# A change to a kernel

A Trainium2 kernel in raw Bass. Each change is traced through the code before it is run; then its result is given, and at the end why.

## The inputs

From the reference program:

~~~python
D_MODEL = 1024
BATCH = 1
SEQ = 256
DEPTH = 1
D_MIX = D_MODEL
N_MIXERS = 4
GROUP_W = D_MIX // N_MIXERS
HEAD_DIM = 64
N_HEADS_GROUP = GROUP_W // HEAD_DIM
QK_SCALE = HEAD_DIM ** -0.5
POOL_WINDOWS = (2, 4, 8, 16)
POOL_CH = GROUP_W // len(POOL_WINDOWS)
MAX_WINDOW = 16
RWKV_DECAY_LORA = 64
RWKV_A_LORA = 64
RWKV_GATE_LORA = 128
RWKV_COLS = 3 * GROUP_W + RWKV_DECAY_LORA + RWKV_A_LORA + RWKV_GATE_LORA
RWKV_GN_EPS = 64e-5
GLA_GATE_LORA = 16
GLA_GATE_TAU = 16.0
GLA_COLS = 4 * GROUP_W + GLA_GATE_LORA
CHUNK = 64
D_IN = GROUP_W + 4 * GROUP_W + RWKV_COLS + GLA_COLS
D_FF = 2816
NORM_EPS = 1e-6
GATE_FLOOR = 1e-30
DEPTH_2 = 2
GRID_W = 64
NA_HEADS = 16
NA_HEAD_DIM = D_MODEL // NA_HEADS
NA_WIN_H = 8
NA_WIN_W = 16
MLA_HEADS = 16
MLA_Q_LORA = D_MODEL // 4
MLA_KV_LORA = D_MODEL // 8
MLA_NOPE = 64
MLA_ROPE = 32
MLA_V = 64
ROPE_THETA = 10000.0
Q_BLOCK = 128
FFN_DIM = 2816
N_EXPERTS = 8
TOP_K = 2
EXPERT_DIM = 1792
_drawn_inputs = setup_inputs
def setup_inputs(seed=0):
    out = dict(first_inputs(seed))
    for name, value in second_inputs(seed + 1).items():
        if name != "x":
            out[name + "_2"] = value
    return out
def setup_inputs(seed=0):
    import zlib
    import numpy as np
    out = dict(_drawn_inputs(seed))
    spreads = {}
    factors = {'pool_b': 6.183,
     'rwkv_k_k': 3.78,
     'rwkv_ln_b': 8.0,
     'na_rpb_2': 4.934,
     'mla_q_norm_2': 8.0,
     'mla_kv_norm_2': 8.0,
     'final_norm_2': 5.563}
    for name, (base, spread) in spreads.items():
        noise = np.random.default_rng([zlib.crc32(name.encode()), seed]).standard_normal(out[name].shape)
        drawn = base * np.exp(spread * noise) if base else spread * noise
        out[name] = __import__('jax').numpy.asarray(drawn.astype(out[name].dtype))
    for name, factor in factors.items():
        out[name] = (out[name] * factor).astype(out[name].dtype)
    return out
~~~

## The kernel

This version passes the check below. Parts that the changes do not touch are left out, as marked.

~~~python
from itertools import zip_longest
from contextlib import ExitStack
import numpy as np
import concourse.bass as bass
from concourse import mybir
F32 = mybir.dt.float32
F32R = mybir.dt.float32r
BF16 = mybir.dt.bfloat16
U32 = mybir.dt.uint32
ALU = mybir.AluOpType
ACT = mybir.ActivationFunctionType
AX_X = mybir.AxisListType.X
P = 128
T = 256
D = 1024
KT = D // P
NB = T // P
CW = 256
CHUNK = KT * CW
# ... lines 20 to 25 stand in the diff
MH = G // HD
RCHUNK = 64
NCH = T // RCHUNK
MIX_TILES = 26
GLA_LORA = 16
ADA_W = 384
ADA_UNITS = 2 * 6 * D // ADA_W
MODS = 6 * KT
AH = 16
GRID = 64
ROWS = T // GRID
WIN_H, WIN_W = 8, 16
QL, ROPE, QH = 256, 32, 96
EPS = 1e-6
# ... lines 40 to 42 left out
VECTORS = [
# ... lines 44 to 47 left out
    ("mla_q_norm_2", GT), ("mla_kv_norm_2", 1), ("final_norm_2", KT),
]
NVEC = sum(n for _, n in VECTORS)
# ... lines 51 to 53 left out
def shape_constants():
    s, t = np.arange(P)[:, None], np.arange(P)[None, :]
    main = {"ident": s == t, "ones": np.ones((P, P)), "headsum": s // HD == t // HD}
    same = s // RCHUNK == t // RCHUNK
    main["before"] = same & (s < t)
    main["upto"] = same & (s <= t)
    main["after"] = same & (s > t)
    for m in (1, 2, 4, 8, 16, 32, 64):
        pair = (s // (2 * m) == t // (2 * m)) & (s // m % 2 == 0) & (t // m % 2 == 1)
        main[f"level{m}"] = pair
        if m < RCHUNK:
            main[f"levelT{m}"] = pair.T
    w = np.array([2, 4, 8, 16])[(np.arange(GT)[None, :] * 2 + np.arange(P)[:, None] // 64)]
    count = np.minimum(np.arange(T)[None, None, :] + 1, w[:, :, None])
# ... lines 68 to 73 stand in the diff
    attn = {"window": np.where((k >= first) & (k < first + WIN_W), 0.0, NEG)}
    n = ROPE // 4
    inv = (np.float32(10000.0) ** (-np.arange(n, dtype=np.float32) / np.float32(n))).astype(np.float32)
    pos = np.arange(T)
    ang = np.concatenate([(pos // GRID).astype(np.float32)[:, None] * inv,
                          (pos % GRID).astype(np.float32)[:, None] * inv], axis=-1).astype(np.float32)
    cos, sin = np.ones((P, T)), np.zeros((P, T))
    cos[HD:QH] = np.repeat(np.cos(ang), 2, axis=1).T
    sin[HD:QH] = np.repeat(np.sin(ang), 2, axis=1).T
    turn = np.zeros((P, P))
    for i in range(ROPE // 2):
        a, b = HD + 2 * i, HD + 2 * i + 1
        turn[b, a], turn[a, b] = -1.0, 1.0
    place, placeturn = np.zeros((P, P)), np.zeros((P, P))
    for i in range(ROPE):
        place[i, HD + i] = 1.0
        placeturn[i] = turn[HD + i]
    attn |= {"cos": cos, "sin": sin, "turn": turn, "place": place, "placeturn": placeturn}
    def pack(parts):
        at, where = 0, {}
        for name, a in parts.items():
            where[name] = (at, a.shape[1])
            at += a.shape[1]
        return np.ascontiguousarray(np.concatenate([a.astype(np.float32) for a in parts.values()], 1)), where
    return pack(main), pack(attn)
class Lane:
    def __init__(self, sem):
        self.sem, self.n, self.queue, self.seen = sem, 0, [], {}
    def mark(self):
        return (self.sem, self.n)
    def wait(self, *marks):
        for m in marks:
            if m is None:
                continue
            sem, value = m
            if value > 0 and self.seen.get(sem.name, 0) < value:
                self.seen[sem.name] = value
                self.queue.append(lambda e, s=sem, v=value: e.wait_ge(s, v))
    def step(self, make, *after):
        self.wait(*after)
        self.n += 1
        self.queue.append(lambda e: make(e).then_inc(self.sem, 1))
        return self.mark()
    def plain(self, make):
        self.queue.append(make)
    def loop(self, first, end, body):
        def run(e):
            with e.Fori(first, end) as i:
                body(e, i)
        if end - first > 1:
            self.queue.append(run)
        elif end > first:
            self.queue.append(lambda e: body(e, first))
def build_program(nc, a, out):
    (_, MAIN), (_, ATT) = shape_constants()
    stack = ExitStack()
    with stack:
        def sb(name, shape, dt=F32, ctx=stack):
            return ctx.enter_context(nc.sbuf_tensor("sb_" + name, shape, dt))
        def sem(name):
            return stack.enter_context(nc.semaphore(name))
        bank = [stack.enter_context(nc.psum_tensor(f"bank{i}", [P, 512], F32)) for i in range(8)]
        pe, act, dve, pool, sp = (Lane(sem("done_" + n)) for n in ("pe", "act", "dve", "pool", "sp"))
        raw = [sb(f"raw{s}", [P, CHUNK]) for s in range(3)]
        whi = [sb(f"whi{s}", [P, CHUNK], F32R) for s in range(3)]
        wlo = [sb(f"wlo{s}", [P, CHUNK], F32R) for s in range(3)]
        x = sb("x", [P, KT, T])
        xn = sb("xn", [P, KT, T])
# ... lines 142 to 144 left out
        hhi = sb("hhi", [P, 2, T], F32R)
        hlo = sb("hlo", [P, 2, T], F32R)
        sil = sb("sil", [P, 2, T])
        ada_raw = sb("ada_raw", [P, KT, ADA_W])
# ... lines 149 to 153 left out
        rstd = sb("rstd", [P, 2, T])
# ... lines 155 to 157 left out
        def C(name, p0=0, p1=P):
            at, n = MAIN[name]
            return cst[p0:p1, at:at + n]
        def V(name, i=0, p0=0, p1=P):
            return vec[p0:p1, VEC[name] + i:VEC[name] + i + 1]
        ident, ones = C("ident"), C("ones")
        def dma(lane, dst, src, name, *after):
            s = sem("in_" + name)
            lane.wait(*after)
            lane.queue.append(lambda e: e.dma_start(dst, src).then_inc(s, 16))
            return (s, 16)
        scratch_free = [[]]
        def meet():
            marks = [l.mark() for l in (pe, act, dve, pool)]
            scratch_free[0] = marks
            for l in (pe, act, dve, pool):
                l.wait(*marks)
# ... lines 175 to 178 left out
        for l in (pe, act, dve, pool):
            l.wait(got_vec, got_cst)
        m_zero = pool.step(lambda e: e.memset(zero[:, :], 0.0))
        m_cact = act.step(lambda e: e.activation(cact[:, :], vec[:, VEC["c_2"]:VEC["c_2"] + KT], ACT.Silu), got_vec)
        dve.wait(m_cact)
        pe.wait(m_zero)
        m_eps = pool.step(lambda e: e.memset(epss[:, 0:1], EPS))
        act.wait(pool.step(lambda e: e.memset(epss[:, 1:2], GN_EPS)), m_eps)
        s_raw = [sem(f"raw_landed{s}") for s in range(3)]
        s_hi = [sem(f"high_ready{s}") for s in range(3)]
        s_lo = [sem(f"low_ready{s}") for s in range(3)]
        s_used = [sem(f"weights_used{s}") for s in range(3)]
        uses = [0, 0, 0]
        turn = [0]
        split_ahead = []
        for s in range(3):
            pe.plain(lambda e, s=s: e.sem_inc(s_used[s], 1))
            act.plain(lambda e, s=s: e.sem_inc(s_hi[s], 1))
            dve.plain(lambda e, s=s: e.sem_inc(s_lo[s], 1))
        def load(e, s, n, src):
            e.wait_ge(s_lo[s], n + 1)
            e.dma_start(raw[s][:, :], src).then_inc(s_raw[s], 16)
        def high(e, s, n):
            e.wait_ge(s_raw[s], 16 * n + 16)
            e.wait_ge(s_used[s], n + 1)
            e.activation(whi[s][:, :], raw[s][:, :], ACT.Copy).then_inc(s_hi[s], 1)
        def low(e, s, n):
            e.wait_ge(s_hi[s], n + 2)
            e.tensor_tensor(wlo[s][:, :], raw[s][:, :], whi[s][:, :], ALU.subtract).then_inc(s_lo[s], 1)
        def fetch(src):
            if split_ahead and src is not None and split_ahead[0][2] is src:
                s, nth, _ = split_ahead.pop(0)
# ... lines 211 to 213 left out
        def fetch_now(src):
            s = turn[0]
            nth = uses[s]
# ... lines 217 to 225 left out
        def product(e, dst, w, x_parts, first, last, skip=False):
            (wh, wl), (xh, xl) = w, x_parts
            e.matmul(dst, wh, xh, start=first, stop=False, skip_group_check=skip)
            e.matmul(dst, wh, xl, start=False, stop=False, skip_group_check=skip)
            return e.matmul(dst, wl, xh, start=False, stop=last, skip_group_check=skip)
        def wtile(s, at):
            return whi[s][:, at:at + P], wlo[s][:, at:at + P]
        def square_sum(src, tiles, dst, *after):
            marks = []
            buf = lambda k: (sil if k % 4 < 2 else sq)[:, k % 2, :]
            for k in range(tiles):
                mine = (after[k],) if len(after) == tiles else after
                m = act.step(lambda e, k=k: e.activation(buf(k), src(k), ACT.Square),
                             *mine, marks[k - 4] if k >= 4 else None)
                marks.append(pe.step(lambda e, k=k: e.matmul(dst, ones, buf(k),
                                                             start=k == 0, stop=k == tiles - 1), m))
            return marks[-1]
        def inv_root(dst, src, scale, eps, *after):
            bias = epss[:, 0:1] if eps == EPS else epss[:, 1:2]
            m = act.step(lambda e: e.activation(dst, src, ACT.Sqrt, bias=bias, scale=scale), *after)
            return dve.step(lambda e: e.reciprocal(dst, dst), m)
        def norm(gain, shift, after, *also):
            act.wait(*also)
            dve.wait(*also)
            m = square_sum(lambda k: x[:, k, :], KT, bank[6][:, 0:T], *after)
            m_r = inv_root(rstd[:, 0, :], bank[6][:, 0:T], 1.0 / D, EPS, m)
            parts, mh = [], []
# ... lines 253 to 267 left out
        def split_xn(m):
            parts = []
            for k in range(0, KT, 2):
                mh = act.step(lambda e, k=k: e.activation(xhi[:, k:k + 2, :], xn[:, k:k + 2, :], ACT.Copy),
                              *(m[k:k + 2] if isinstance(m, list) else (m,)))
                ml = dve.step(lambda e, k=k: e.tensor_tensor(xlo[:, k:k + 2, :], xn[:, k:k + 2, :],
# ... lines 274 to 276 left out
        s_silu, s_mult, s_hhi, s_hlo = sem("silu_done"), sem("mult_done"), sem("h_high"), sem("h_low")
        s_ada_raw, s_ada, s_chain, s_adr = sem("ada_landed"), sem("ada_partial"), sem("ada_chain"), sem("ada_summed")
        s_ctmp = sem("h_before_weighting")
        for l, s in ((pe, s_adr), (dve, s_ada), (act, s_silu), (dve, s_mult), (dve, s_hlo)):
            l.plain(lambda e, s=s: e.sem_inc(s, 1))
        units_before = [0]
        GATE, UP, MODP = bank[4], bank[5], bank[7]
        def ffn(w, n, ada_first, ada_n, weight, parts, free, following, ada_after=None):
# ... lines 285 to 288 left out
            C_ = turn[0]
            b0 = {A_: na, B_: nb, C_: uses[C_]}
# ... lines 291 to 297 left out
            def sp_ada(e, j):
                e.wait_ge(s_ada, ada_first + j + 1)
                e.dma_start(ada_raw[:, :, :], a["ada"][ada_first + j]).then_inc(s_ada_raw, 16)
            def sp_down(e, j):
                load(e, C_, b0[C_] + j, w[j, 2])
            def a_hhi(e, j):
                e.wait_ge(s_mult, u0 + j + 2)
                e.wait_ge(s_used[C_], b0[C_] + j + 1)
                e.activation(hhi[:, :, :], h[:, :, :], ACT.Copy).then_inc(s_hhi, 1)
            def a_silu(e, j):
                e.wait_ge(s_used[A_], b0[A_] + j + 2)
                e.wait_ge(s_mult, u0 + j + 1)
                e.activation(sil[:, :, :], GATE[:, :], ACT.Silu).then_inc(s_silu, 1)
            def v_hlo(e, j):
                e.wait_ge(s_hhi, u0 + j + 1)
                e.tensor_tensor(hlo[:, :, :], h[:, :, :], hhi[:, :, :], ALU.subtract).then_inc(s_hlo, 1)
            def v_mult(e, j):
                e.wait_ge(s_used[B_], b0[B_] + j + 2)
                e.wait_ge(s_hlo, u0 + j + 1)
                e.wait_ge(s_silu, u0 + j + 2)
                if weight is None:
                    e.tensor_tensor(h[:, :, :], sil[:, :, :], UP[:, :], ALU.mult).then_inc(s_mult, 1)
                else:
                    e.tensor_tensor(h[:, :, :], sil[:, :, :], UP[:, :], ALU.mult).then_inc(s_ctmp, 1)
                    e.wait_ge(s_ctmp, j + 1)
                    e.tensor_tensor(h[:, :, :], h[:, :, :], weight(j), ALU.mult).then_inc(s_mult, 1)
            def v_ada(e, j):
# ... lines 325 to 327 left out
                e.tensor_scalar(ada_acc[:, :], ada_raw[:, 0, :], cact[:, 0:1], None, ALU.mult).then_inc(s_chain, 1)
                for k in range(1, KT):
                    e.wait_ge(s_chain, c0 + k)
                    e.scalar_tensor_tensor(ada_acc[:, :], ada_raw[:, k, :], cact[:, k:k + 1], ada_acc[:, :],
                                           ALU.mult, ALU.add).then_inc(s_ada if k == KT - 1 else s_chain, 1)
# ... lines 333 to 338 left out
            def p_gate(e, j, s, dst, free_sem, parts=None):
                e.wait_ge(s_lo[s], b0[s] + j + 2)
                e.wait_ge(free_sem, u0 + j + 1)
                for m in range(CW // P):
                    for k in range(KT):
                        if parts is not None and m == 0:
                            e.wait_ge(*parts[k])
                        l = product(e, dst[:, m * T:(m + 1) * T], wtile(s, k * CW + m * P),
                                    (xhi[:, k, :], xlo[:, k, :]), k == 0, k == KT - 1)
                l.then_inc(s_used[s], 1)
            def p_down(e, j):
                e.wait_ge(s_lo[C_], b0[C_] + j + 2)
                e.wait_ge(s_hlo, u0 + j + 2)
                for m in range(KT):
                    for k in range(2):
                        l = product(e, bank[m // 2][:, (m % 2) * T:(m % 2 + 1) * T],
                                    wtile(C_, k * D + m * P), (hhi[:, k, :], hlo[:, k, :]),
                                    False, False, skip=True)
                l.then_inc(s_used[C_], 1)
# ... lines 358 to 386 left out
            sp.wait(ada_after)
# ... lines 388 to 411 left out
            pe.wait(*free)
# ... lines 413 to 426 left out
        def linear(chunks, evac, parts, following):
            marks, done, slots = [], [], []
            n = len(chunks)
            def run(e, s, form, dst, first):
                for m in range(2):
                    for k in range(KT):
                        if first and m == 0:
                            e.wait_ge(*parts[k])
                        if form == "channels":
                            o = dst[:, m * T:(m + 1) * T]
                            l = product(e, o, wtile(s, k * CW + m * P), (xhi[:, k, :], xlo[:, k, :]),
                                        k == 0, k == KT - 1)
                        else:
                            o = dst[:, m * CW:(m + 1) * CW]
                            wh, wl = (z[s][:, k * CW:(k + 1) * CW] for z in (whi, wlo))
                            xh, xl = (z[:, k, m * P:(m + 1) * P] for z in (xhi, xlo))
                            l = product(e, o, (xh, xl), (wh, wl), k == 0, k == KT - 1)
                l.then_inc(s_used[s], 1)
            for c, (src, form) in enumerate(chunks):
                s, nth = fetch(src)
                slots.append(s)
                pe.wait((s_lo[s], nth + 2), marks[c - 3] if c >= 3 else None)
# ... lines 449 to 453 left out
            for c in range(max(n - 2, 0), n):
                marks.append(evac(c, bank[4 + slots[c]], done[c]))
            return marks
        def add_half(m):
            r = []
            for b in range(4):
                r += 2 * [dve.step(lambda e, b=b: e.scalar_tensor_tensor(
                    x[:, 2 * b:2 * b + 2, :], bank[b][:, :].rearrange("p (k t) -> p k t", k=2), 0.5,
                    x[:, 2 * b:2 * b + 2, :], ALU.mult, ALU.add), m)]
            return r
        def add_gated(gate, m):
            return [dve.step(lambda e, k=k: e.scalar_tensor_tensor(
                x[:, k, :], bank[k // 2][:, (k % 2) * T:(k % 2 + 1) * T], gate(k), x[:, k, :],
                ALU.mult, ALU.add), m) for k in range(KT)]
        def add_chunks(gate):
            def evac(c, b, m):
                r = None
                for i in range(2):
                    k = 2 * c + i
                    src = b[:, i * T:(i + 1) * T]
                    if gate is None:
                        r = dve.step(lambda e, k=k, src=src: e.tensor_tensor(x[:, k, :], src, x[:, k, :], ALU.add), m)
                    else:
                        r = dve.step(lambda e, k=k, src=src: e.scalar_tensor_tensor(
# ... lines 478 to 483 stand in the diff
                  for n in ("w_in", "w_out", "na_qk", "na_v", "na_o", "mla_o")}
        env |= {"first": first, "chunks": chunks}
        ahead(*first["ffn1"])
        m = norm(lambda k: V("norm_ffn1", k), None, [got_x])
        m = ffn(a["ffn1"], FFN_UNITS, 0, FFN_UNITS, None, m, [], chunks["w_in"][:2])
        mx = add_half(m)
        m = norm(lambda k: V("norm_mix", k), None, mx)
        mx = token_mixer(env, m)
        m = norm(lambda k: V("norm_ffn2", k), None, mx)
        m = ffn(a["ffn2"], FFN_UNITS, FFN_UNITS, FFN_UNITS, None, m, [], chunks["na_qk"][:2], mx[-1])
        mx = add_half(m)
        mm = square_sum(lambda k: x[:, k, :], KT, bank[6][:, 0:T], *mx)
        mm = inv_root(rstd[:, 0, :], bank[6][:, 0:T], 1.0 / D, EPS, mm)
        mx = [dve.step(lambda e, k=k: e.scalar_tensor_tensor(x[:, k, :], x[:, k, :], V("norm_final", k),
                                                             rstd[:, 0, :], ALU.mult, ALU.mult), mm)
              for k in range(KT)]
        def take_mod(layer, pieces):
            b = VEC["b_ada_2"] + layer * MODS
            mt = dve.step(lambda e: e.tensor_tensor(mod[:, layer, :], MODP[:, layer * MODS:(layer + 1) * MODS],
                                                    vec[:, b:b + MODS], ALU.add), (s_adr, pieces + 1))
            for part in (1, 4):
                sl = mod[:, layer, part * KT:(part + 1) * KT]
                mt = dve.step(lambda e, sl=sl: e.tensor_scalar_add(sl, sl, 1.0), mt)
            return mt
        def M(layer, part):
            return lambda k: mod[:, layer, part * KT + k:part * KT + k + 1]
        mt = take_mod(0, 2 * FFN_UNITS)
        m = norm(M(0, 1), M(0, 0), mx, mt)
        mx = neighbourhood(env, M(0, 2), m)
        m = norm(M(0, 4), M(0, 3), mx)
        m = ffn(a["ffn3"], FFN_UNITS, 2 * FFN_UNITS, ADA_UNITS - 2 * FFN_UNITS, None, m, [], chunks["mla_o"][:2])
        mx = add_gated(M(0, 5), m)
        mt = take_mod(1, ADA_UNITS)
        m = norm(M(1, 1), M(1, 0), mx, mt)
# ... lines 518 to 538 stand in the diff
                def run(e, lane=lane):
                    for item in lane.queue:
                        item(e)
                attach(run)
def token_mixer(env, m_in):
    a, sb, bank, pe, act, dve, pool = (env[n] for n in ("a", "sb", "bank", "pe", "act", "dve", "pool"))
    C, V, ident, ones, dma, meet = (env[n] for n in ("C", "V", "ident", "ones", "dma", "meet"))
    linear, square_sum, inv_root, rstd, y = (env[n] for n in ("linear", "square_sum", "inv_root", "rstd", "xn"))
    with ExitStack() as outer:
        p = sb("p", [P, MIX_TILES, T], ctx=outer)
        tok = sb("tok", [P, NB, T], ctx=outer)
        lora = sb("lora", [P, 2, G], ctx=outer)
        g2 = sb("g2", [P, G], ctx=outer)
        gw2 = sb("gw2", [GLA_LORA, G], ctx=outer)
# ... lines 553 to 557 left out
        w_lora = [dma(pool, lora[0:64, 0, :], a["rwkv_w2"], "rwkv_w2", m_z),
                  dma(pool, lora[64:128, 1, :], a["rwkv_a2"], "rwkv_a2", m_z),
                  dma(pool, g2[:, :], a["rwkv_g2"], "rwkv_g2"),
                  dma(pool, gw2[:, :], a["gla_w2"], "gla_w2"),
                  dma(pool, wga[:, :, :], a["w_in_ga"], "w_in_ga")]
        w_pool = [dma(pool, wp[i % 2 * 64:i % 2 * 64 + 64, i // 2, i % 2 * 64:i % 2 * 64 + 64],
                      a["pool_w"][i], f"pool_w{i}", m_zp) for i in range(4)]
        def evac(c, b, m):
            dst = p[:, 2 * c:2 * c + 2, :]
# ... lines 567 to 577 left out
        for l in (pe, act, dve, pool):
            l.wait(*ready, *w_lora, *w_pool)
# ... lines 580 to 603 left out
        with ExitStack() as c1:
# ... lines 605 to 613 left out
            for i, w in enumerate((1, 2, 4, 8)):
                nxt = 1 + i % 2 if i < 2 else (1 if i == 2 else 2)
                src, dst = wb[cur], wb[nxt]
                m = TT(pool, dst[:, :, pad:], src[:, :, pad:], src[:, :, pad - w:pad - w + T], ALU.add, m, m1, m2, *takes)
                tile, half = i // 2, i % 2 * 64
# ... lines 619 to 629 left out
        def gated_attention(q, k, g, vt, dst, *after):
# ... lines 631 to 638 left out
            def decay(n):
# ... lines 640 to 647 left out
                lo, hi = (lambda z: v3(z)[:, :, 0:w]), (lambda z: v3(z)[:, :, w:2 * w])
# ... lines 649 to 659 left out
            def pairs(n):
                w, qz = levels[n], qpad[n % 2]
                lhs, *wait = ready[n]
                for ti in range(GT):
                    bk = bank[2 * (n % 2) + ti]
                    for blk in range(NB if w < P else 1):
                        tb = blk if w < P else 1
                        m = MM(bk[:, blk * T:(blk + 1) * T], lhs[:, ti * T + blk * P:ti * T + (blk + 1) * P],
                               qz[:, :, ti, tb * P:(tb + 1) * P], True, True, *wait, copied.get(n - 2))
                read[n] = m
            def collect(n):
                w = levels[n]
                for ti in range(GT):
                    bk = bank[2 * (n % 2) + ti]
# ... lines 674 to 684 left out
            last = len(levels) - 1
# ... lines 686 to 694 left out
            for hh in range(MH):
# ... lines 696 to 699 left out
                mo = MM(bank[5][hp:hp + HD, ti * T + P:(ti + 1) * T], lh(1), sc[:, hh, 2, :], False, True, ms)
            return AC(dst, bank[5][:, :].rearrange("p (k t) -> p k t", k=2), ACT.Copy, mo)
        unit = outer.enter_context(env["nc"].sbuf_tensor("sb_unit", [P, T], F32))
        dve.wait(pool.step(lambda e: e.memset(unit[:, :], 1.0)))
        gate = sb("gate", [P, GT, T], ctx=outer)
# ... lines 705 to 714 left out
        ex = [sb(f"ex{i}", [P, GT * T], ctx=gat) for i in range(2)]
# ... lines 716 to 719 left out
        dve.wait(m)
        pe.wait(m)
# ... lines 722 to 724 left out
        m1 = dve.step(lambda e: e.reciprocal(lbs[:, 2:4], lbs[:, 0:2]), m0)
        m1 = TT(dve, lbs[:, 0:2], lbs[:, 0:2], lbs[:, 2:4], ALU.mult, m1)
        m1 = TT(dve, lbs[:, 4:6], lbs[:, 0:2], lbs[:, 0:2], ALU.subtract, m1)
# ... lines 728 to 734 left out
        m1 = TS(dve, gate[:, :, :], hf, 1e-30, None, ALU.max, None, mf)
# ... lines 736 to 738 left out
        mo = gated_attention(hq, hf, gate[:, :, :], hi_, hq, mq, mk, mg)
# ... lines 740 to 761 left out
        mo = gated_attention(gq, gk, gate[:, :, :], gv, gq, mq, mg)
# ... lines 763 to 768 left out
        with ExitStack() as c3:
# ... lines 770 to 793 left out
            for i in range(GT):
                mc = dve.step(lambda e, i=i: e.tensor_tensor_scan(cum[:, i, :], C("chunkkeep"), gate[:, i, :], 0.0,
# ... lines 796 to 827 left out
            end = c4[:, :, RCHUNK - 1:RCHUNK].broadcast_to([P, GT * NCH, RCHUNK])
# ... lines 829 to 845 left out
            flat = lambda z: z.rearrange("p k t -> p (k t)").rearrange("p (n t) -> p n t", t=P)
# ... lines 847 to 858 left out
            def tile_stages(ti):
# ... lines 860 to 925 left out
                for c in (0, 2, 1):
                    if c == 1:
                        pe.wait(m2)
# ... lines 929 to 978 left out
    step, n = ap.ap[-1]
    return bass.AP(tensor=ap.tensor, offset=ap.offset + step * (n - 1), ap=[*ap.ap[:-1], [-step, n]])
def attend(env, ctx, tag, scores, values, scale, bias, m_ready, order=None):
    sb, bank, pe, act, dve, pool = (env[n] for n in ("sb", "bank", "pe", "act", "dve", "pool"))
    ident, y = env["ident"], env["xn"]
    s = [env["h"], env["sil"], sb(f"s2_{tag}", [P, NB, T], ctx=ctx)]
    pt = [env["rstd"], sb(f"pt_{tag}", [P, NB, T], ctx=ctx)]
    mx = sb(f"mx_{tag}", [P, AH, 4], ctx=ctx)
    m_exp, m_nrm, m_pv, m_tr, m_out = {}, {}, {}, {}, {}
    m_sread, m_tread = {}, {}
    def softmax(i):
        sb_, bk = s[i % 3], bank[i % 2]
# ... lines 991 to 1002 left out
        m1 = dve.step(lambda e: e.tensor_scalar(mx[:, i, 0:2], mx[:, i, 0:2], -scale, None, ALU.mult), m1)
# ... lines 1004 to 1015 left out
    def transposed(i):
        bk = bank[2 + i % 2]
# ... lines 1018 to 1025 left out
    def weigh(i):
        hp, bk = i % 2 * HD, bank[4 + i // 2 % 2]
# ... lines 1028 to 1031 left out
        if i % 2:
            dst, src = y[:, i // 2, :], bk[:, 0:T]
            if order is not None:
                dst, src = order(dst), src.rearrange("p (r c) -> p r c", c=GRID)
# ... lines 1036 to 1044 left out
def neighbourhood(env, gate, m_in):
    a, sb, bank, act, dve, pool = (env[n] for n in ("a", "sb", "bank", "act", "dve", "pool"))
    dma, meet, linear = (env[n] for n in ("dma", "meet", "linear"))
    assert ROWS <= WIN_H
    (_, _), (_, att) = shape_constants()
    with ExitStack() as ctx:
# ... lines 1051 to 1072 left out
        def evac_qk(c, b, m):
            dst = (q if c < 4 else k)[:, 2 * (c % 4):2 * (c % 4) + 2, :]
            src = b[:, :].rearrange("p (k t) -> p k t", k=2)
            if c < 4:
                dst, src = backwards(dst.rearrange("p k (r c) -> p (k r) c", c=GRID)), \
                    src.rearrange("p k (r c) -> p (k r) c", c=GRID)
            return dve.step(lambda e: e.tensor_scalar(dst, src, QK_SCALE if c < 4 else 1.0, None, ALU.mult), m)
        def evac_v(c, b, m):
            dst = v[:, :, c * CW:(c + 1) * CW]
            return act.step(lambda e: e.activation(dst, b[:, :].rearrange("p (b n) -> p b n", b=NB), ACT.Copy), m)
        ch = env["chunks"]
        m1 = linear([(w, "channels") for w in ch["na_qk"]] + [(w, "tokens") for w in ch["na_v"]],
                    lambda c, b, m: evac_qk(c, b, m) if c < 8 else evac_v(c - 8, b, m), m_in, ch["na_o"][:2])
# ... lines 1086 to 1096 left out
def latent(env, gate, m_in):
    a, sb, bank, pe, act, dve, pool = (env[n] for n in ("a", "sb", "bank", "pe", "act", "dve", "pool"))
    dma, meet, linear, V, y = (env[n] for n in ("dma", "meet", "linear", "V", "xn"))
    square_sum, inv_root, rstd = (env[n] for n in ("square_sum", "inv_root", "rstd"))
    (_, _), (_, att) = shape_constants()
    with ExitStack() as ctx:
# ... lines 1103 to 1129 left out
        for l in (pe, dve, act, pool):
            l.wait(*got)
# ... lines 1132 to 1145 left out
        m1 = dve.step(lambda e: e.tensor_tensor(kr[rp, :], bank[2][rp, 0:T], A("cos", None, HD, QH), ALU.mult), m)
        m2 = dve.step(lambda e: e.tensor_tensor(k[rp, 0, :], bank[2][rp, T:2 * T], A("sin", None, HD, QH), ALU.mult), m)
        m1 = dve.step(lambda e: e.tensor_tensor(kr[rp, :], kr[rp, :], k[rp, 0, :], ALU.add), m1, m2)
# ... lines 1149 to 1152 left out
        for b in range(NB):
            for hf in range(2):
                bk = bank[4 + hf]
# ... lines 1156 to 1196 left out
def router(env, ctx, m_in):
    a, sb, bank, pe, act, dve, pool = (env[n] for n in ("a", "sb", "bank", "pe", "act", "dve", "pool"))
    dma, meet, C, ident, xn = (env[n] for n in ("dma", "meet", "C", "ident", "xn"))
    E = EXPERTS
    marks = env["scratch_free"][0]
    comb = sb("comb", [P, E, T], ctx=ctx)
    wr = sb("wr", [P, KT, E], ctx=ctx)
    pr = sb("pr", [P, NB, E], ctx=ctx)
    st = sb("rst", [P, NB], ctx=ctx)
# ... lines 1206 to 1216 left out
    m = dve.step(lambda e: e.reduce_max(st[:, :], pr[:, :, :], AX_X), m)
    m = TT(pr[:, :, :], pr[:, :, :], wide(st[:, :]), ALU.subtract, m)
    m = act.step(lambda e: e.activation(pr[:, :, :], pr[:, :, :], ACT.Exp), m)
    def normalise(m):
        m = dve.step(lambda e: e.reduce_sum(st[:, :], pr[:, :, :], AX_X), m)
        m = dve.step(lambda e: e.reciprocal(st[:, :], st[:, :]), m)
        return TT(pr[:, :, :], pr[:, :, :], wide(st[:, :]), ALU.mult, m)
    m = normalise(m)
    for b in range(NB):
        other = pr[:, b, :].rearrange("p (n j) -> p n j", n=1).broadcast_to([P, E, E])
        own = pr[:, b, :].rearrange("p (j n) -> p j n", n=1).broadcast_to([P, E, E])
        m1 = TT(gt[:, b], other, own, ALU.is_gt, m)
        m2 = TT(eq[:, b], other, own, ALU.is_equal, m)
        m2 = TT(eq[:, b], eq[:, b], C("earlier").rearrange("p (e j) -> p e j", e=E), ALU.mult, m2)
        m3 = TT(gt[:, b], gt[:, b], eq[:, b], ALU.add, m1, m2)
        m4 = dve.step(lambda e, b=b: e.reduce_sum(eq[:, b, 0, :], gt[:, b], AX_X), m3)
        m5 = dve.step(lambda e, b=b: e.tensor_scalar(eq[:, b, 0, :], eq[:, b, 0, :], 1.5, None, ALU.is_lt), m4)
        ml = TT(pr[:, b, :], pr[:, b, :], eq[:, b, 0, :], ALU.mult, m5)
    m = normalise(ml)
    for i in range(E):
        bk = bank[1 + i // 2 % 4]
        for b in range(NB):
            mm = pe.step(lambda e, i=i, b=b, bk=bk: e.matmul(
                bk[:, (i % 2) * T + b * P:(i % 2) * T + (b + 1) * P],
                pr[:, b, i:i + 1].broadcast_to([P, P]), ident, start=True, stop=True), m)
# ... lines 1242 to 1249 stand in the diff
    f = w_out.shape[0]
    down = w_out.reshape(f // CW, 2, P, D).transpose(0, 2, 1, 3).reshape(-1, P, CHUNK)
    return np.stack([column_chunks(w_in[:, :f]), column_chunks(w_in[:, f:]), down], axis=1)
def layout(inp):
    g = {k: np.asarray(v) for k, v in inp.items()}
    (main, _), (att, _) = shape_constants()
    tiles = lambda w: w.reshape(-1, P, w.shape[-1]).transpose(1, 0, 2)
    vec = np.concatenate([g[n].reshape(-1, P).T for n, _ in VECTORS], axis=1)
    w_in = g["w_in"][0]
    qkv = g["na_w_qkv_2"][0]
    ada = g["w_ada_2"].reshape(2, KT, P, 6 * D // ADA_W, ADA_W).transpose(0, 3, 2, 1, 4)
    moe_in, moe_out = g["moe_w_gu_2"][0], g["moe_w_down_2"][0]
    return {
        "x": tiles(g["x"][0].T), "vec": vec, "cst": main, "att": att,
# ... lines 1264 to 1266 left out
        "moe": np.concatenate([ffn_chunks(moe_in[e], moe_out[e]) for e in range(EXPERTS)]),
# ... lines 1268 to 1272 left out
        "na_qk": column_chunks(qkv[:, :2 * D]), "na_v": column_chunks(qkv[:, 2 * D:]),
# ... lines 1274 to 1277 left out
        "router": tiles(g["moe_w_router_2"][0]),
# ... lines 1279 to 1291 left out
~~~

## The check

Each version is built for the chip and then run in the instruction-level simulator with its race detector on. The run must end, and the outputs must be finite and agree with the reference within bounds. A version can fail by a data race, a semaphore race, a deadlock, NaN or inf, wrong values, a read of memory that it has not written, or a refusal by the build. The simulator fills memory that was never written with NaN and refuses most reads of bytes that still belong to an earlier tile.

## Change 1, to the kernel above

~~~diff
--- before.py
+++ after.py
@@ -20,6 +20,7 @@
 FFN_UNITS = 2816 // CW
 EXPERTS = 8
 EXPERT_UNITS = 1792 // CW
+SLOTS = P
 G = 256
 GT = G // P
 HD = 64
@@ -68,6 +69,7 @@
     main["invcount"] = (np.float32(1) / count.astype(np.float32)).reshape(P, GT * T)
     e = np.arange(EXPERTS)
     main["earlier"] = np.broadcast_to((e[None, :] < e[:, None]).reshape(1, -1), (P, EXPERTS * EXPERTS))
+    main["slot"] = s + 1.0
     main["chunkkeep"] = np.broadcast_to((np.arange(T) % RCHUNK != 0)[None, :], (P, T))
     q, k = GRID - 1 - np.arange(P)[:, None] % GRID, np.arange(GRID)[None, :]
     first = np.clip(q - WIN_W // 2, 0, GRID - WIN_W)
@@ -478,6 +480,46 @@
                             x[:, k, :], src, gate(k), x[:, k, :], ALU.mult, ALU.add), m)
                 return r
             return evac
+        s_stored = {k: sem(f"stored{k}") for k in (3, 7)}
+        def store(k, m):
+            sp.wait(m)
+            sp.plain(lambda e: e.dma_start(out[:, k - 3:k + 1, :], xn[:, k - 3:k + 1, :]).then_inc(s_stored[k], 16))
+            return (s_stored[k], 16)
+        def finish(mx):
+            mm = square_sum(lambda k: x[:, k, :], KT, bank[4][:, 0:T], *mx)
+            mm = inv_root(rstd[:, 0, :], bank[4][:, 0:T], 1.0 / D, EPS, mm)
+            stored = []
+            for k in range(KT):
+                m = dve.step(lambda e, k=k: e.scalar_tensor_tensor(xn[:, k, :], x[:, k, :], V("final_norm_2", k),
+                                                                   rstd[:, 0, :], ALU.mult, ALU.mult), mm)
+                if k % 4 == 3:
+                    stored.append(store(k, m))
+            sp.wait(*stored)
+        def fork(flag, m_flag, fits, general):
+            lanes = (sp, act, dve, pe, pool)
+            for l in lanes:
+                l.wait(m_flag)
+            counters = (uses, turn, split_ahead, units_before)
+            kept = [list(z) for z in counters]
+            base = [(l.n, dict(l.seen), l.queue) for l in lanes]
+            ways = []
+            for way in (fits, general):
+                for z, was in zip(counters, kept):
+                    z[:] = was
+                for l, (n, seen, _) in zip(lanes, base):
+                    l.n, l.seen, l.queue = n, dict(seen), []
+                way()
+                ways.append([l.queue for l in lanes])
+            for i, (l, (_, _, before)) in enumerate(zip(lanes, base)):
+                def run(e, i=i):
+                    over = e.value_load(flag[0:1, 0:1], min_val=0, max_val=1)
+                    with e.If(over < 1):
+                        for item in ways[0][i]:
+                            item(e)
+                    with e.If(over > 0):
+                        for item in ways[1][i]:
+                            item(e)
+                l.queue = before + [run]
         env = dict(locals())
         first = {n: (a[n][0, 0], a[n][0, 1]) for n in ("ffn1", "ffn2", "ffn3", "moe")}
         chunks = {n: [a[n][c] for c in range(a[n].shape[0])]
@@ -518,21 +560,14 @@
         mx = latent(env, M(1, 2), m)
         m = norm(M(1, 4), M(1, 3), mx)
         with ExitStack() as ctx:
-            comb, mc = router(env, ctx, m[-1])
-            m = ffn(a["moe"], EXPERTS * EXPERT_UNITS, 0, 0,
-                    lambda j: comb[:, bass.ds(j // EXPERT_UNITS, 1), :].broadcast_to([P, 2, T])
-                    if not isinstance(j, int) else
-                    comb[:, j // EXPERT_UNITS:j // EXPERT_UNITS + 1, :].broadcast_to([P, 2, T]), m, [mc], [])
-        mx = add_gated(M(1, 5), m)
-        mm = square_sum(lambda k: x[:, k, :], KT, bank[6][:, 0:T], *mx)
-        mm = inv_root(rstd[:, 0, :], bank[6][:, 0:T], 1.0 / D, EPS, mm)
-        stored = []
-        for k in range(KT):
-            m = dve.step(lambda e, k=k: e.scalar_tensor_tensor(xn[:, k, :], x[:, k, :], V("final_norm_2", k),
-                                                               rstd[:, 0, :], ALU.mult, ALU.mult), mm)
-            if k % 4 == 3:
-                stored.append(dma(sp, out[:, k - 3:k + 1, :], xn[:, k - 3:k + 1, :], f"stored{k}", m))
-        sp.wait(*stored)
+            comb, pos, taken, flag, mc, m_flag = router(env, ctx, m[-1])
+            def dense():
+                mo = ffn(a["moe"], EXPERTS * EXPERT_UNITS, 0, 0,
+                         lambda j: comb[:, bass.ds(j // EXPERT_UNITS, 1), :].broadcast_to([P, 2, T])
+                         if not isinstance(j, int) else
+                         comb[:, j // EXPERT_UNITS:j // EXPERT_UNITS + 1, :].broadcast_to([P, 2, T]), m, [mc], [])
+                finish(add_gated(M(1, 5), mo))
+            fork(flag, m_flag, lambda: finish(dispatched(env, ctx, comb, pos, taken, mc, M(1, 5))), dense)
         with nc.Block() as block:
             for lane, attach in ((sp, block.sync), (act, block.scalar), (dve, block.vector),
                                  (pe, block.tensor), (pool, block.gpsimd)):
@@ -1242,8 +1277,250 @@
         if i % 2:
             mc = dve.step(lambda e, i=i, bk=bk: e.tensor_copy(
                 comb[:, i - 1:i + 1, :], bk[:, :].rearrange("p (k t) -> p k t", k=2)), mm)
+    pos = env["ada_raw"][:, :, :].rearrange("p k n -> p (k n)")[:, 0:E * T].rearrange("p (e t) -> p e t", e=E)
+    taken, flag = sb("taken", [P, E, T], ctx=ctx), sb("flag", [1, 1], mybir.dt.int32, ctx=ctx)
+    one = env["ones"][:, 0:1].broadcast_to([P, T])
+    m1 = dve.step(lambda e: e.tensor_scalar(taken[:, :, :], comb[:, :, :], 0.0, None, ALU.is_gt), mc)
+    for i in range(E):
+        m1 = dve.step(lambda e, i=i: e.tensor_tensor_scan(pos[:, i, :], one, taken[:, i, :], 0.0,
+                                                          ALU.mult, ALU.add), m1)
+    m1 = dve.step(lambda e: e.reduce_max(st[:, 0:1], pos[:, :, T - 1], AX_X), m1)
+    m1 = dve.step(lambda e: e.tensor_scalar(st[:, 1:2], st[:, 0:1], float(SLOTS), None, ALU.is_gt), m1)
+    m_flag = dve.step(lambda e: e.tensor_copy(flag[:, :], st[0:1, 1:2]), m1)
     meet()
-    return comb, mc
+    return comb, pos, taken, flag, mc, m_flag
+def dispatched(env, ctx, comb, pos, taken, mc, gate):
+    a, sb, bank, pe, act, dve, sp = (env[n] for n in ("a", "sb", "bank", "pe", "act", "dve", "sp"))
+    sem, ident, x, xn, C = (env[n] for n in ("sem", "ident", "x", "xn", "C"))
+    raw, whi, wlo, s_raw, s_hi, s_lo, s_used = (env[n] for n in ("raw", "whi", "wlo", "s_raw", "s_hi",
+                                                                 "s_lo", "s_used"))
+    product, w = env["product"], a["moe"]
+    sil, h, hhi, hlo = (env[n][:, 0, :] for n in ("sil", "h", "hhi", "hlo"))
+    UNITS, PAIR, EU = EXPERTS * EXPERT_UNITS, 2 * EXPERT_UNITS, EXPERT_UNITS
+    (A_, na, _), (B_, nb, _) = env["split_ahead"]
+    env["split_ahead"].clear()
+    C_ = env["turn"][0]
+    b0 = {A_: na, B_: nb, C_: env["uses"][C_]}
+    xt = sb("xtok", [P, NB, D], ctx=ctx)
+    pick = sb("pick", [P, NB, EXPERTS, SLOTS], ctx=ctx)
+    xg = [[sb(f"slots_{n}{i}", [P, KT, SLOTS], F32R, ctx=ctx) for n in ("hi", "lo")] for i in range(2)]
+    ysl = sb("yslots", [P, D], ctx=ctx)
+    flat = lambda z: z.rearrange("p k t -> p (k t)")
+    raw2 = {A_: flat(taken[:, :, :]), B_: flat(xn[:, :, :]),
+            C_: flat(env["ada_raw"][:, :, :])[:, 0:CHUNK]}
+    s_raw2 = {s: sem(f"raw2_landed{s}") for s in range(3)}
+    n_silu, n_mult, n_ht, n_hhi, n_hlo = (sem("moe_" + n) for n in ("silu", "mult", "turned", "high", "low"))
+    n_gath, n_xhi, n_xlo, n_y, n_scat, n_add = (
+        sem("moe_" + n) for n in ("gathered", "slots_high", "slots_low", "outcome", "scattered", "added"))
+    act.plain(lambda e: e.sem_inc(n_y, 1))
+    dve.plain(lambda e: e.sem_inc(n_add, 1))
+    ACC, GATE, UP, HT = bank[0:2], bank[2], bank[3], bank[4]
+    SC = (bank[5], bank[6], bank[7], bank[5])
+    m_s = dve.step(lambda e: e.scalar_tensor_tensor(comb[:, :, :], pos, C("slot"), comb[:, :, :],
+                                                    ALU.is_equal, ALU.mult), mc)
+    m_x = []
+    for b in range(NB):
+        for q in range(2):
+            bk = bank[2 * b + q]
+            for k in range(4):
+                m = pe.step(lambda e, b=b, k=4 * q + k, kk=k, bk=bk: e.transpose(
+                    bk[:, kk * P:(kk + 1) * P], xn[:, k, b * P:(b + 1) * P], ident))
+            m_x.append(act.step(lambda e, b=b, q=q, bk=bk: e.activation(
+                xt[:, b, q * 512:(q + 1) * 512], bk[:, :], ACT.Copy), m))
+    for b in range(NB):
+        for q in range(2):
+            bk = bank[4 + 2 * b + q]
+            for k in range(4):
+                m = pe.step(lambda e, b=b, k=4 * q + k, kk=k, bk=bk: e.transpose(
+                    bk[:, kk * P:(kk + 1) * P], comb[:, k, b * P:(b + 1) * P], ident), m_s)
+            m_p = dve.step(lambda e, b=b, q=q, bk=bk: e.tensor_scalar(
+                pick[:, b, 4 * q:4 * q + 4, :], bk[:, :].rearrange("p (e t) -> p e t", e=4), 0.0, None,
+                ALU.is_gt), m)
+    pe.wait(*m_x, m_p)
+    def load(e, s, n, odd, kind):
+        e.wait_ge(s_lo[s], b0[s] + n if odd is not None else b0[s] + 1)
+        if odd:
+            e.dma_start(raw2[s], w[n, kind]).then_inc(s_raw2[s], 16)
+        else:
+            e.dma_start(raw[s][:, :], w[n, kind]).then_inc(s_raw[s], 16)
+    def high(e, s, n, odd, nth):
+        if odd:
+            e.wait_ge(s_raw2[s], 16 * nth + 16)
+        else:
+            e.wait_ge(s_raw[s], 16 * (b0[s] + nth) + 16)
+        e.wait_ge(s_used[s], b0[s] + n + 1)
+        e.activation(whi[s][:, :], raw2[s] if odd else raw[s][:, :], ACT.Copy).then_inc(s_hi[s], 1)
+    def low(e, s, n, odd):
+        e.wait_ge(s_hi[s], b0[s] + n + 2)
+        e.tensor_tensor(wlo[s][:, :], raw2[s] if odd else raw[s][:, :], whi[s][:, :],
+                        ALU.subtract).then_inc(s_lo[s], 1)
+    def p_half(e, j, s, dst, which, ks):
+        hi, lo = xg[which]
+        for k in ks:
+            cols = slice(k * CW, (k + 1) * CW)
+            l = product(e, dst[:, 0:CW], (hi[:, k, :], lo[:, k, :]), (whi[s][:, cols], wlo[s][:, cols]),
+                        k == 0, k == KT - 1)
+        if k == KT - 1:
+            l.then_inc(s_used[s], 1)
+    def p_gate(e, j, which):
+        e.wait_ge(s_lo[A_], b0[A_] + j + 2)
+        p_half(e, j, A_, GATE, which, range(KT))
+    def p_up(e, j, which):
+        e.wait_ge(s_lo[B_], b0[B_] + j + 2)
+        p_half(e, j, B_, UP, which, range(KT))
+    def p_turn(e, j):
+        e.wait_ge(n_mult, j + 1)
+        for i in range(2):
+            l = e.transpose(HT[:, i * P:(i + 1) * P], h[:, i * P:(i + 1) * P], ident)
+        l.then_inc(n_ht, 1)
+    def p_down(e, j, first, last):
+        e.wait_ge(s_lo[C_], b0[C_] + j + 2)
+        e.wait_ge(n_hlo, j + 1)
+        for k in range(2):
+            parts = (hhi[:, k * P:(k + 1) * P], hlo[:, k * P:(k + 1) * P])
+            for half in range(2):
+                cols = slice(k * D + half * 512, k * D + (half + 1) * 512)
+                l = product(e, ACC[half][:, :], parts, (whi[C_][:, cols], wlo[C_][:, cols]),
+                            first and k == 0, last and k == 1)
+        l.then_inc(s_used[C_], 1)
+    def p_gather(e, ex, q):
+        for kk in range(4):
+            k = 4 * q + kk
+            for b in range(NB):
+                l = e.matmul(bank[5 + q][:, kk * P:(kk + 1) * P], xt[:, b, k * P:(k + 1) * P],
+                             pick[:, b, bass.ds(ex, 1), :].rearrange("p e t -> p (e t)"),
+                             start=b == 0, stop=b == NB - 1)
+        l.then_inc(n_gath, 1)
+    def p_scatter(e, ex):
+        e.wait_ge(n_y, ex + 2)
+        e.wait_ge(n_add, 4 * ex + 1)
+        for b in range(4):
+            if b == 3:
+                e.wait_ge(n_add, 4 * ex + 2)
+            for i in range(2):
+                k = 2 * b + i
+                l = e.matmul(SC[b][:, i * T:(i + 1) * T], ysl[:, k * P:(k + 1) * P],
+                             comb[:, bass.ds(ex, 1), :].rearrange("p e t -> p (e t)"), start=True, stop=True)
+            l.then_inc(n_scat, 1)
+    def a_silu(e, j):
+        e.wait_ge(s_used[A_], b0[A_] + j + 2)
+        e.activation(sil, GATE[:, 0:CW], ACT.Silu).then_inc(n_silu, 1)
+    def a_hhi(e, j):
+        e.wait_ge(n_ht, j + 1)
+        e.activation(hhi, HT[:, 0:2 * P], ACT.Copy).then_inc(n_hhi, 1)
+    def a_slots(e, ex, q, g, which):
+        e.wait_ge(n_gath, g + 1)
+        e.activation(xg[which][0][:, 4 * q:4 * q + 4, :], bank[5 + q][:, :].rearrange("p (k t) -> p k t", k=4),
+                     ACT.Copy).then_inc(n_xhi, 1)
+    def a_outcome(e, ex, j):
+        e.wait_ge(s_used[C_], b0[C_] + j + 2)
+        for half in range(2):
+            l = e.activation(ysl[:, half * 512:(half + 1) * 512], ACC[half][:, :], ACT.Copy)
+        l.then_inc(n_y, 1)
+    def v_mult(e, j):
+        e.wait_ge(s_used[B_], b0[B_] + j + 2)
+        e.wait_ge(n_silu, j + 1)
+        e.tensor_tensor(h, sil, UP[:, 0:CW], ALU.mult).then_inc(n_mult, 1)
+    def v_hlo(e, j):
+        e.wait_ge(n_hhi, j + 1)
+        e.tensor_tensor(hlo, HT[:, 0:2 * P], hhi, ALU.subtract).then_inc(n_hlo, 1)
+    def v_slots(e, ex, q, g, which):
+        e.wait_ge(n_xhi, g + 1)
+        e.tensor_tensor(xg[which][1][:, 4 * q:4 * q + 4, :], bank[5 + q][:, :].rearrange("p (k t) -> p k t", k=4),
+                        xg[which][0][:, 4 * q:4 * q + 4, :], ALU.subtract).then_inc(n_xlo, 1)
+    def v_add(e, ex):
+        e.wait_ge(n_add, 4 * ex + 1)
+        for b in range(4):
+            e.wait_ge(n_scat, 4 * ex + b + 1)
+            for i in range(2):
+                k = 2 * b + i
+                l = e.scalar_tensor_tensor(x[:, k, :], SC[b][:, i * T:(i + 1) * T], gate(k), x[:, k, :],
+                                           ALU.mult, ALU.add)
+            l.then_inc(n_add, 1)
+    def steps(pp):
+        for i in range(PAIR):
+            j = PAIR * pp + i
+            half, u = divmod(i, EU)
+            more = lambda n, j=j: not isinstance(j, int) or j + n < UNITS
+            yield i, j, half, u, 2 * pp + half, more
+    GATHER = (2, 3)
+    def sp_pair(e, pp):
+        for i, j, half, u, ex, more in steps(pp):
+            for s, ahead_by, kind in ((C_, 2, 2), (A_, 4, 0), (B_, 4, 1)):
+                if more(ahead_by):
+                    load(e, s, j + ahead_by, i % 2, kind)
+    def act_pair(e, pp):
+        for i, j, half, u, ex, more in steps(pp):
+            high(e, C_, j, i % 2, 7 * pp + i // 2)
+            if more(1):
+                e.wait_ge(n_mult, j + 1)
+                a_silu(e, j + 1)
+            a_hhi(e, j)
+            if u in GATHER and more(EU):
+                a_slots(e, ex + 1, u - 2, 2 * ex + u, 1 - half)
+            if more(2):
+                high(e, A_, j + 2, i % 2, 7 * pp + i // 2 + 1)
+            if u == EU - 1:
+                a_outcome(e, ex, j)
+            if more(2):
+                high(e, B_, j + 2, i % 2, 7 * pp + i // 2 + 1)
+    def dve_pair(e, pp):
+        for i, j, half, u, ex, more in steps(pp):
+            low(e, C_, j, i % 2)
+            v_hlo(e, j)
+            if u in GATHER and more(EU):
+                v_slots(e, ex + 1, u - 2, 2 * ex + u, 1 - half)
+            if more(2):
+                low(e, A_, j + 2, i % 2)
+            if more(1):
+                v_mult(e, j + 1)
+            if more(2):
+                low(e, B_, j + 2, i % 2)
+            if u == EU - 1:
+                v_add(e, ex)
+    def pe_pair(e, pp):
+        for i, j, half, u, ex, more in steps(pp):
+            end = u == EU - 1
+            which = 1 - half if end else half
+            if u in GATHER and more(EU):
+                e.wait_ge(n_add, 4 * ex + 1)
+                p_gather(e, ex + 1, u - 2)
+            if more(1):
+                if end:
+                    e.wait_ge(n_xlo, 2 * ex + 4)
+                e.wait_ge(n_silu, j + 1)
+                p_gate(e, j + 1, which)
+            p_turn(e, j)
+            if end:
+                p_down(e, j, False, True)
+            if more(1):
+                p_up(e, j + 1, which)
+            if not end:
+                if u == 0:
+                    e.wait_ge(n_y, ex + 1)
+                p_down(e, j, u == 0, False)
+            else:
+                p_scatter(e, ex)
+    sp.wait(m_x[-1], m_s, *env["scratch_free"][0])
+    for s, n, kind in ((C_, 0, 2), (A_, 1, 0), (B_, 1, 1), (C_, 1, 2), (A_, 2, 0), (B_, 2, 1), (A_, 3, 0), (B_, 3, 1)):
+        sp.plain(lambda e, s=s, n=n, kind=kind: load(e, s, n, n % 2 if n else None, kind))
+    for q in range(2):
+        pe.plain(lambda e, q=q: p_gather(e, 0, q))
+        act.plain(lambda e, q=q: a_slots(e, 0, q, q, 0))
+        dve.plain(lambda e, q=q: v_slots(e, 0, q, q, 0))
+    pe.plain(lambda e: e.wait_ge(n_xlo, 2))
+    pe.plain(lambda e: p_gate(e, 0, 0))
+    pe.plain(lambda e: p_up(e, 0, 0))
+    act.plain(lambda e: a_silu(e, 0))
+    act.plain(lambda e: high(e, A_, 1, 1, 0))
+    dve.plain(lambda e: low(e, A_, 1, 1))
+    dve.plain(lambda e: v_mult(e, 0))
+    act.plain(lambda e: high(e, B_, 1, 1, 0))
+    dve.plain(lambda e: low(e, B_, 1, 1))
+    for lane, body in ((sp, sp_pair), (act, act_pair), (dve, dve_pair), (pe, pe_pair)):
+        lane.loop(0, EXPERTS // 2 - 1, body)
+        lane.plain(lambda e, body=body: body(e, EXPERTS // 2 - 1))
+    return [(n_add, 4 * (EXPERTS - 1) + 2 + k // 2) for k in range(KT)]
 def column_chunks(w):
     return w.reshape(KT, P, -1, CW).transpose(2, 1, 0, 3).reshape(-1, P, CHUNK)
 def ffn_chunks(w_in, w_out):
~~~

### Trace

1. Hunks in order.
- `SLOTS = P`, so 128.
- `main["slot"] = s + 1.0`: one more column in `cst`.
- `finish`: the old tail, with its sums moved from `bank[6]` to `bank[4]`, and stores on `s_stored`.
- `fork`: every lane reads `flag` and runs one of two traced queues.
- The call site: router, then `dispatched` or the old dense `ffn`.
- `router`: adds `taken`, `flag`, and `pos` in `ada_raw`.
- `dispatched`: five new kinds of SBUF tile, all eight banks, second landing buffers in `taken`, `xn` and `ada_raw`, and 14 semaphores.

2. Constants. `s` is `[P,1]`, so `slot` is `[P,1]`, a legal per-partition scalar. Partition p holds p+1, and `MAIN` packs by each array's width. `finish` reads `V("final_norm_2")` as before.

3. Fork bookkeeping. Each way starts from the same `l.n`, a copy of `seen`, an empty queue and the kept `uses`, `turn`, `split_ahead` and `units_before`. `env["split_ahead"].clear()` in the first way is undone by `z[:] = was`. Does a lane read `flag` early? `l.wait(m_flag)` goes into the old queue before `base` is captured, so it runs before `value_load`. The branches test `over < 1` and `over > 0`, so exactly one runs, and nothing later depends on the counts of the branch not taken.

4. Router additions. `pos` needs 8·256 = 2048 of `ada_raw`'s 3072 elements. Its last user was `latent`, whose matmuls read it as `wuq` and were awaited at `meet()`. `taken` is written from `comb` after `mc`; the scans multiply by one and add, each with a mark. The `[P,8]` view `pos[:, :, T - 1]` reduces to `[P,1]`. The flag is 1 only above 128 slots. All of it precedes `meet()`.

5. Meaning of slots. `m_s` gives comb[p,e,t] = weight where pos = p+1. An untaken token has weight 0, so its repeated position is harmless. The transposed comb, tested above 0, is `pick[t,b,e,slot]`. Gather: `xt[t,d]` stationary and pick moving give [d,slot]. Scatter: `ysl[slot,d]` and comb[slot,t] give [d,t]. Gate and up give [slot,256], `p_turn` gives [ff,slot], and down gives [slot,512] in two banks. Shapes agree.

6. Space. The nine chunk buffers take 72 KiB; x, xn, xhi and xlo 32; `ada_raw` 12; `cst` about 13; h, hhi, hlo, sil and sq 10; `rstd`, `ada_acc` and small ones about 6. With comb 8, taken 8, xtok 8, pick 8, xg 16 and yslots 4, plus router pieces near 2, the total is about 199 KiB against about 208. Some declarations are left out, so this is an estimate; it does not come near enough to call a refusal.

7. Landing buffers. Are the aliases free? `sp.wait(m_x[-1], m_s, ...)`: `m_x[-1]` is the ACT evacuation after the last xn transpose, and `m_s` is the last reader of `pos`; `taken` was last read before it. Lengths are 2048 for all three. For unit n the wait is `s_lo >= b0+n`, which is low(n-2), since low(n) leaves b0+n+2. For n=1 it is b0+1, into a fresh raw2. C unit 0 passes `None` and waits b0+1. Correct.

8. Landing counts. C at j=14pp+i uses nth = 7pp+i//2: j=0 gives 0, j=1 gives 0 on raw2, j=15 gives 7. A and B at j+2 add 1: unit 2 waits 16(b0+1)+16, its second even load. Unit 1 uses nth 0 in the preamble. At j=41, the last looped unit, j+4 = 45 < 56, so `more` being always true there is sound. The last pair is called with ints and stops at 55.

9. First trip. PE: gathers 0 and 1, n_xlo=2, gate0, up0. ACT: silu0, high A1 (needs gate0), high B1 (needs up0). DVE: low A1, mult0, low B1. Then j=0: gate1 waits n_silu 1 and low A1; turn0 waits n_mult 1; up1; down0 waits n_hlo 1 and low C0. ACT does high C0, silu1 after gate1, hhi0 after turn0. DVE does low C0, hlo0, low A2, mult1 after up1. No lane waits on a later item of a lane that waits on it.

10. Reuse inside a unit. `h` is rewritten by mult(j+1), which waits up(j+1), issued after turn(j); the Trainium skill's TensorE page says matmuls start and complete in program order. `sil` waits n_mult j+1. HT: turn(j) follows down(j-1), which waited n_hlo j. hhi: high C(j) waited down(j-1) first, and hlo follows through s_hi. UP is rewritten after turn(j) has seen mult(j). All ordered.

11. Expert boundary, j=6. gate7 waits n_xlo 4; slots at u=2,3 used g=2,3 with n_gath 3,4, giving 4. It uses `xg[1]`, as does up7. down6 closes the sums, and a_outcome waits s_used[C] b0+8. ACT puts it after high A8, which needs gate7 only. Scatter0 waits n_y 2 and n_add 1. down7 waits n_y 2 before restarting ACC. Middle case ex=3: scatter waits n_add 13, that is 1+4·3. No cycle.

12. In the unit loop bank 5 has three uses. Gather(ex+1) waits n_add 4ex+1, all adds of ex-1. Scatter(ex) follows the n_xlo wait, so ACT and DVE have left banks 5 and 6. The fourth scatter part waits n_add 4ex+2, the add from bank 5. For ex=7 there is no new gather, and bank 5's previous reads were awaited at j=48. The start flags clear only banks whose earlier groups have closed.

13. ScalarE and VectorE instructions without their own increment: a_outcome's first copy and v_add's first of two adds. The PSUM page of the Trainium skill gives ScalarE and VectorE as strict FIFO queues; the increment sits on the later instruction and the pair touches disjoint bytes. The consumer waits for the second one's completion, so the first is covered.

14. Last trip and `finish`. Unit 55: hlo55, then v_add(7) takes n_add to 33. Returned marks are 30,30,31,31,32,32,33,33; each matches the add that wrote x[k]. Does `square_sum` hit a bank in use? It starts at 30 while banks 6 and 7 may be read, but `bank[4]` was last read by hlo55, before v_add(7). `sil` was last read by mult55, also earlier. xn is written after low B55, which read it as raw2. Stores wait on the DVE mark.

15. Operands. The F32R pairs are slot parts against whi/wlo, the form "tokens" already uses. DVE instructions read at most one PSUM tensor. GpSimd does no PSUM work here. `bass.ds(ex, 1)` on PE operands and an If around a Fori rely on builder behaviour not visible here; nothing printed contradicts them.

16. Weighing. No fault was found on either branch. The riskiest new access is the DMA into `xn` as raw2[B_], closed by `sp.wait(m_x[-1], ...)`, with bank 5 closed by `e.wait_ge(n_add, 4 * ex + 2)`. What remains is space and the register branch. The forecast is that the version will pass.

Verdict before the run: it passes the check (chance of passing: 77 in 100).

### Result

The version passed the check.

## Why change 1 passed

A near version failed with a data race:

~~~text
PsumBankConflict: PSUM bank conflict (core 0): PE WRITE(bank6) and the earlier DVE READ(bank6) both use PSUM bank 6, partitions 0-31, and nothing orders them: the earlier instruction is DVE instruction #1535 and engine PE is only synchronized with DVE instructions through #1533.
[cut]
~~~

From that version to this one:

~~~diff
--- before.py
+++ after.py
@@ -487,6 +487,6 @@
             return (s_stored[k], 16)
         def finish(mx):
-            mm = square_sum(lambda k: x[:, k, :], KT, bank[6][:, 0:T], *mx)
-            mm = inv_root(rstd[:, 0, :], bank[6][:, 0:T], 1.0 / D, EPS, mm)
+            mm = square_sum(lambda k: x[:, k, :], KT, bank[4][:, 0:T], *mx)
+            mm = inv_root(rstd[:, 0, :], bank[4][:, 0:T], 1.0 / D, EPS, mm)
             stored = []
             for k in range(KT):
~~~

The easiest place to break is `finish` after `dispatched`. The marks returned for expert 7 are 30, 30, 31, 31, 32, 32, 33, 33. `square_sum` starts its first matmul once the mark for k=0, value 30, has been met. At that point only expert 7's first two adds, which read `bank[5]`, are known to be done; `v_add` may still be reading `SC[1]`, which is `bank[6]`.

The near version summed into `bank[6][:, 0:T]`. Its message reports a PE write of bank 6 against DVE read #1535, with PE synchronized only through #1533. That likely means the second add of the b=1 pair against the increment of the b=0 pair; the message does not name the source lines. The rule comes from the message and the Trainium skill's PSUM page: two engines on one bank and quadrant must be ordered, even at different addresses.

`bank[4][:, 0:T]` removes it. In this way bank 4 is `HT`, last read by `a_hhi` and `v_hlo` of unit 55, and PE waited for `n_hlo` in `p_down` before the last scatter. In the dense way the adds read only `bank[k // 2]`, banks 0 to 3. The old tail could use `bank[6]` because only that way existed.

On a chip. No chip run of this version is shown, and a pass in the simulator leaves that open.

The trace in hindsight. The forecast was right. Step 14 decided it: it saw that matmuls start at 30 "while banks 6 and 7 may be read" and closed on bank 4, the near version's exact fault.

False in step 1: "five new kinds of SBUF tile"; `dispatched` declares four (`xt`, `pick`, `xg`, `ysl`). False in step 12: for ex=7 "bank 5's previous reads were awaited at j=48". That wait covers the slot reads; expert 6's adds read bank 5 afterwards, and scatter 7 awaits them at j=55 with `n_add` 29.

Step 6 was an estimate over left-out declarations; the build settles that the space fits. Step 15 left `bass.ds` on PE and the If around a Fori to the builder; the build accepts them. Which branch the inputs took is not printed.

To carry over. When a new producer releases a consumer through staggered marks, check the bank the consumer writes against banks that the later marks still cover, not only the data each mark stands for.
